# A change to a kernel

A Trainium2 kernel in Tile for eight cores. Each change is traced through the code before it is run; then its result is given, and at the end why.

## The inputs

From the reference program:

~~~python
D_MODEL = 1024
BATCH = 1
SEQ = 512
DEPTH = 1
D_MIX = D_MODEL
D_CONV = 512
N_CONV_GROUPS = 8
CONV_WIDTH = 3
N_HEADS = 8
HEAD_DIM = 64
D_ATTN = N_HEADS * HEAD_DIM
D_IN = 3 * D_CONV + 3 * D_ATTN
MOBA_BLOCK = 256
MOBA_TOPK = 3
Q_CHUNK = 64
N_GROUPS = 4
EXPERTS_PER_GROUP = 8
N_EXPERTS = N_GROUPS * EXPERTS_PER_GROUP
TOP_K_INNER = 2
D_EXPERT = 512
DISPATCH_BLOCK = 256
PLE_DIM = 256
LN_EPS = 1e-5
DEEPNORM_ALPHA = (2 * DEPTH) ** 0.25
DEEPNORM_BETA = (8 * DEPTH) ** -0.25
kernel_name = "hymba_conv_moba_hmoe_deepnorm"
_drawn_inputs = setup_float32
def setup_float32(seed: int = 0) -> dict:
    key = jax.random.key(0)
    ks = jax.random.split(key, 20)
    f32 = jnp.float32
    nrm = lambda k, shape, sc: jax.random.normal(k, shape, f32) * sc
    L = DEPTH
    return {
        "x": nrm(ks[0], (BATCH, SEQ, D_MODEL), 1.0),
        "p": nrm(ks[1], (DEPTH, BATCH, SEQ, PLE_DIM), 1.0),
        "w_in": nrm(ks[2], (L, D_MODEL, D_IN), D_MODEL ** -0.5),
        "w_conv": nrm(ks[3], (L, CONV_WIDTH, D_CONV), CONV_WIDTH ** -0.5),
        "w_out": nrm(ks[4], (L, D_MIX, D_MODEL), D_MIX ** -0.5 * DEEPNORM_BETA),
        "ln1_g": 1.0 + nrm(ks[5], (L, D_MODEL), 0.02),
        "ln1_b": nrm(ks[6], (L, D_MODEL), 0.02),
        "w_router_g": nrm(ks[7], (L, D_MODEL, N_GROUPS), D_MODEL ** -0.5),
        "b_router_g": nrm(ks[8], (L, N_GROUPS), 0.01),
        "w_router_e": nrm(ks[9], (L, D_MODEL, N_EXPERTS), D_MODEL ** -0.5),
        "b_router_e": nrm(ks[10], (L, N_EXPERTS), 0.01),
        "w_gate": nrm(ks[11], (L, N_EXPERTS, D_MODEL, D_EXPERT), D_MODEL ** -0.5),
        "w_up": nrm(ks[12], (L, N_EXPERTS, D_MODEL, D_EXPERT), D_MODEL ** -0.5),
        "w_down": nrm(ks[13], (L, N_EXPERTS, D_EXPERT, D_MODEL), D_EXPERT ** -0.5 * DEEPNORM_BETA),
        "w_ple_gate": nrm(ks[14], (L, D_MODEL, D_MODEL), D_MODEL ** -0.5),
        "w_ple_proj": nrm(ks[15], (L, PLE_DIM, D_MODEL), PLE_DIM ** -0.5 * DEEPNORM_BETA),
        "ln2_g": 1.0 + nrm(ks[16], (L, D_MODEL), 0.02),
        "ln2_b": nrm(ks[17], (L, D_MODEL), 0.02),
    }
def setup_float32(seed=0):
    import zlib
    import numpy as np
    out = dict(_drawn_inputs(seed))
    spreads = {}
    factors = {'b_router_g': 21.743, 'b_router_e': 8.0, 'ln2_g': 8.181, 'ln2_b': 8.22}
    for name, (base, spread) in spreads.items():
        noise = np.random.default_rng([zlib.crc32(name.encode()), seed]).standard_normal(out[name].shape)
        drawn = base * np.exp(spread * noise) if base else spread * noise
        out[name] = __import__('jax').numpy.asarray(drawn.astype(out[name].dtype))
    for name, factor in factors.items():
        out[name] = (out[name] * factor).astype(out[name].dtype)
    return out
def setup_inputs():
    return {k: jnp.asarray(v).astype(jnp.bfloat16) for k, v in setup_float32(0).items()}
~~~

## The kernel

This version passes the check below. Parts that the changes do not touch are left out, as marked.

~~~python
import math
import concourse.bass as bass
from concourse import mybir
from concourse.kernels.custom_comms.operand import DstId, get_peer_info, remote_transfer
from concourse.libnrt import ArmIdentity
BF = mybir.dt.bfloat16
F32 = mybir.dt.float32
I32 = mybir.dt.int32
U32 = mybir.dt.uint32
ALU = mybir.AluOpType
ACT = mybir.ActivationFunctionType
AX = mybir.AxisListType
G = [list(range(8))]
ALPHA = 2.0 ** 0.25
EPS = 1e-5
CAP = 64
DEPTH = 6
BATCH_A = 15
BATCH_B = 7
BATCH_C = 2
WARM_RS1 = 0
WARM_ROUTER = 3
WARM_WALL = 6
NEG = -1.0e30
CORES = ("core_a", "core_b", "hbm")
def input_shard_spec():
    return {
        "w_gate": (None, CORES, None, None),
        "w_up": (None, CORES, None, None),
        "w_down": (None, CORES, None, None),
        "w_ple_gate": (None, None, CORES),
        "w_ple_proj": (None, None, CORES),
    }
def kernel(tc, ins, outs):
# ... lines 35 to 40 left out
    def order(later, earlier, sync=False):
        later = getattr(later, "ins", later)
        earlier = getattr(earlier, "ins", earlier)
        cls = mybir.DependencyClass.Sync if sync else mybir.DependencyClass.NoSync
        tc.add_manual_dep(later, earlier.name, mybir.DependencyInfo(cls, mybir.DependencyReason.DATA), reason="order")
    with tc.sbuf_pool(name="big", bufs=1) as big, tc.sbuf_pool(name="wk", bufs=2) as wk:
        nc.scalar.preload_act_table_set("natural_log_exp_and_others")
        ones = big.tile([128, 128], BF, name="ones")
        nc.gpsimd.memset(ones[:], 1.0)
        ident = big.tile([128, 128], BF, name="ident")
        nc.gpsimd.affine_select(
            out=ident[:], in_=ones[:], pattern=[[-1, 128]], compare_op=ALU.is_equal, fill=0.0, base=0, channel_multiplier=1
        )
        zer = big.tile([128, 512], BF, name="zer")
        nc.vector.memset(zer[:], 0.0)
        cmask = big.tile([128, 128], BF, name="cmask")
        nc.gpsimd.affine_select(
            out=cmask[:], in_=zer[:, 0:128], pattern=[[-1, 128]], compare_op=ALU.is_ge, fill=NEG, base=0, channel_multiplier=1
        )
        triu = big.tile([128, 128], BF, name="triu")
        nc.gpsimd.affine_select(
            out=triu[:], in_=ones[:], pattern=[[1, 128]], compare_op=ALU.is_gt, fill=0.0, base=0, channel_multiplier=-1
        )
        iotas = big.tile([128, 64], BF, name="iotas")
        nc.gpsimd.iota(iotas[:], pattern=[[1, 64]], base=1, channel_multiplier=0, allow_small_or_imprecise_dtypes=True)
        hsel = big.tile([2, 128], BF, name="hsel")
        nc.gpsimd.affine_select(
            out=hsel[:].rearrange("h (g c) -> h g c", g=2),
            in_=ones[0:2, :].rearrange("h (g c) -> h g c", g=2),
            pattern=[[1, 2], [0, 64]],
            compare_op=ALU.is_equal,
            fill=0.0,
            base=0,
            channel_multiplier=-1,
        )
        iou = big.tile([64, 32], U32, name="iou")
        nc.gpsimd.iota(iou[:], pattern=[[1, 32]], base=0, channel_multiplier=0)
        pair = big.tile([128, 128], F32, name="pair")
        nc.vector.tensor_scalar(out=pair[:, 0:64], in0=ident[:, 0:64], scalar1=0.5, scalar2=None, op0=ALU.mult)
        nc.vector.scalar_tensor_tensor(
            out=pair[:, 0:64], in0=ident[:, 64:128], scalar=0.5, in1=pair[:, 0:64], op0=ALU.mult, op1=ALU.add
        )
        nc.vector.tensor_copy(out=pair[:, 64:128], in_=pair[:, 0:64])
        pairs = big.tile([128, 128], F32, name="pairs")
        nc.vector.tensor_copy(out=pairs[0:64, :], in_=pair[0:64, :])
        nc.vector.tensor_scalar(out=pairs[64:128, :], in0=pair[64:128, :], scalar1=-1.0, scalar2=None, op0=ALU.mult)
        sel = big.tile([128, 4, 64], BF, name="sel")
        nc.vector.memset(sel[:], 0.0)
        selr = big.tile([128, 16], F32, name="selr")
        nc.vector.tensor_reduce(
            out=selr[:], in_=ident[:].rearrange("p (r q) -> p q r", q=16), axis=AX.X, op=ALU.add
        )
        for t in range(4):
            nc.vector.tensor_copy(out=sel[:, t, t * 16 : t * 16 + 16], in_=selr[:])
        epst = big.tile([128, 1], F32, name="epst")
        nc.vector.memset(epst[:], EPS)
        lnat = big.tile([128, 1], F32, name="lnat")
        nc.vector.memset(lnat[:], math.log(ALPHA))
        def P(i):
            return tc.keep_in_program_order(i)
        def mm(*a, **k):
            return P(nc.tensor.matmul(*a, **k))
        def tr(*a, **k):
            return P(nc.tensor.transpose(*a, **k))
        part2 = big.tile([128, 4, 1024], BF, name="part2")
        xs = []
        for t in range(4):
            xt_ = big.tile([128, 1024], BF, name=f"x{t}", tag=f"x{t}")
            P(nc.sync.dma_start(out=xt_[:], in_=x[t * 128 : (t + 1) * 128, :]))
            xs.append(xt_)
        wi = big.tile([128, 8, 6, 64], BF, name="wi", tag="wi")
        w_in_v = w_in.rearrange("(k p) (s r c) -> p k s r c", p=128, s=6, r=8)
        for s in (3, 4, 5, 0, 2, 1):
            P(nc.sync.dma_start(out=wi[:, :, s, :], in_=w_in_v[:, :, s, bass.ds(pid, 1), :].squeeze(2)))
        wo = big.tile([128, 1024], BF, name="wo", tag="wo")
        w_out_v = w_out.rearrange("(g r c) d -> g r c d", g=2, r=8)
        for g in range(2):
            P(nc.sync.dma_start(out=wo[(1 - g) * 64 : (2 - g) * 64, :], in_=w_out_v[g, bass.ds(pid, 1), :, :].squeeze(0)))
        wcv = big.tile([128, 3], BF, name="wcv")
# ... lines 120 to 123 left out
        wcf = big.tile([128, 3], F32, name="wcf")
        nc.gpsimd.tensor_copy(out=wcf[0:64, :], in_=wcv[0:64, :])
        cdg = big.tile([128, 3, 64], BF, name="cdg")
        for j in range(3):
            nc.gpsimd.tensor_scalar(
                out=cdg[0:64, j, :],
                in0=ident[0:64, 0:64],
                scalar1=wcf[0:64, j : j + 1],
                scalar2=None,
                op0=ALU.mult,
            )
        gbr = big.tile([2, 4, 512], BF, name="gbr")
        for i, n in enumerate(("ln1_g", "ln1_b", "ln2_g", "ln2_b")):
            nc.gpsimd.dma_start(out=gbr[:, i, :], in_=ins[n][0].rearrange("(h d) -> h d", h=2))
        wre = big.tile([128, 2, 4, 32], BF, name="wre")
        wrg = big.tile([128, 2, 4, 4], BF, name="wrg")
# ... lines 140 to 142 left out
        wr = big.tile([128, 8, 40], BF, name="wr")
# ... lines 144 to 146 left out
        rb = big.tile([1, 40], BF, name="rb")
# ... lines 148 to 150 left out
        wga = big.tile([128, 4, 8, 512], BF, name="wga")
        wua = big.tile([128, 4, 8, 512], BF, name="wua")
        wda = big.tile([128, 4, 4, 1024], BF, name="wda")
        wg, wu, wd = ([w[:, e] for e in range(4)] for w in (wga, wua, wda))
        p_sb = big.tile([128, 4, 256], BF, name="p_sb")
        wpp = big.tile([128, 2, 128], BF, name="wpp")
        wpg = big.tile([128, 8, 128], BF, name="wpg")
        queue = []
        def pieces(tile_, src, n):
            k = tile_.shape[1]
            for i in range(n):
                sl = slice(i * k // n, (i + 1) * k // n)
                queue.append((tile_[:, sl, :], src[:, sl, :]))
        queue.append((wpp[:], ins["w_ple_proj"][0].rearrange("(p k) c -> p k c", k=2)))
# ... lines 165 to 171 left out
        for e in range(4):
            pieces(wg[e], ins["w_gate"][0, e].rearrange("(k p) f -> p k f", p=128), 4)
            pieces(wu[e], ins["w_up"][0, e].rearrange("(k p) f -> p k f", p=128), 4)
        for cs, n in ((slice(0, 512), 2), (slice(512, 768), 1), (slice(768, 1024), 1)):
            for e in range(4):
                src = ins["w_down"][0, e].rearrange("(k p) d -> p k d", p=128)
# ... lines 178 to 181 left out
        issued = []
        def weights(n, gate=None):
            for i in range(n):
                if not queue:
                    return
                dst, src = queue.pop(0)
                d = P(nc.sync.dma_start(out=dst, in_=src))
                if len(issued) >= DEPTH:
                    order(d, issued[-DEPTH], sync=True)
                if gate is not None and i == 0:
                    order(d, gate, sync=True)
                issued.append(d)
        weights(BATCH_A)
        pv_id = nc.vector.partition_id()
        pg_id = nc.gpsimd.partition_id()
        selx = big.tile([128, 4, 64], BF, name="selx")
# ... lines 198 to 200 left out
        xT = big.tile([128, 8, 512], BF, name="xT")
        qT = big.tile([64, 512], BF, name="qT")
        kT = big.tile([64, 512], BF, name="kT")
        v_sb = big.tile([128, 4, 64], BF, name="v_sb")
        mixT = big.tile([128, 512], BF, name="mixT")
        gb = {n: big.tile([128, 512], BF, name=n) for n in ("ln1_g", "ln1_b", "ln2_g", "ln2_b")}
        with tc.psum_pool(name="ps1", bufs=2) as ps:
            def warm1(n):
                wt = ps.tile([128, 512], F32, name="wt1", tag="po", bufs=1)
                for i in range(n):
                    mm(wt[:], lhsT=zer[:, 0:128], rhs=zer[:], start=(i == 0), stop=(i == n - 1))
            warm1(5)
            for t in range(4):
                pta = ps.tile([128, 5, 128], BF, name="xta", tag="tp")
                ptb = ps.tile([128, 3, 128], BF, name="xtb", tag="mm")
# ... lines 216 to 220 left out
            def project(outs_, k0, k1):
                for k in range(k0, k1):
                    for half, (ap, s) in enumerate(outs_):
                        mm(
                            ap[half * 64 : half * 64 + 64, :],
                            lhsT=wi[:, k, s, :],
                            rhs=xT[:, k, :],
                            start=(k == 0),
                            stop=(k == 7),
                        )
            pq = ps.tile([128, 512], F32, name="pq", tag="tp")
            pk = ps.tile([128, 512], F32, name="pk", tag="tp")
# ... lines 233 to 235 left out
            scA = ps.tile([128, 512], F32, name="scA", tag="scA", bufs=1)
            scB = ps.tile([128, 512], F32, name="scB", tag="scB", bufs=1)
            scC = ps.tile([128, 256], F32, name="scC", tag="scC", bufs=1)
            sc = [scB[:, 384:512], scC[:, :], scB[:, 0:384], scA[:, :]]
            pr, ri = [None] * 4, [None] * 4
            def scores(t):
                n = (t + 1) * 128
                mm(sc[t], lhsT=qT[:, t * 128 : n], rhs=kT[:, 0:n], start=True, stop=False)
                mm(sc[t][:, t * 128 : n], lhsT=ident[:], rhs=cmask[:], start=False, stop=True)
            nms = [wk.tile([128, 1], F32, name=f"nm{t}") for t in range(4)]
            def row_max(t):
                P(nc.vector.tensor_reduce(out=nms[t][:], in_=sc[t], axis=AX.X, op=ALU.max, negate=True))
            def softmax(t):
                pr[t] = big.tile([128, (t + 1) * 128], BF, name=f"pr{t}")
                rs = wk.tile([128, 1], F32, name=f"rs{t}")
                P(
                    nc.scalar.activation(
                        out=pr[t][:], in_=sc[t], func=ACT.Exp, bias=nms[t][:], scale=1.0, accum_out=rs[:]
                    )
                )
                r = wk.tile([128, 1], F32, name=f"ri{t}")
                P(nc.vector.reciprocal(out=r[:], in_=rs[:]))
                ri[t] = big.tile([128, 128], BF, name=f"dg{t}")
                P(nc.vector.tensor_scalar(out=ri[t][:], in0=ident[:], scalar1=r[:], scalar2=None, op0=ALU.mult))
            pTs_ = [None] * 4
            def probs_t(t, tag):
                ptp = ps.tile([128, 4, 128], F32, name="ptp", tag=tag, bufs=1 if tag == "scB" else 2)
                for kb in range(t + 1):
                    mm(ptp[:, kb, :], lhsT=pr[t][:, kb * 128 : (kb + 1) * 128], rhs=ri[t][:], start=True, stop=True)
                pT = big.tile([128, 4, 128], BF, name=f"pT{t}")
                if t < 1:
                    P(nc.vector.tensor_copy(out=pT[:, 0 : t + 1, :], in_=ptp[:, 0 : t + 1, :]))
                else:
                    P(nc.scalar.copy(out=pT[:, 0 : t + 1, :], in_=ptp[:, 0 : t + 1, :]))
                pTs_[t] = pT
            def values(t):
                n = (t + 1) * 128
                for kb in range(t + 1):
                    mm(
                        po[0:64, t * 128 : n],
                        lhsT=v_sb[:, kb, :],
                        rhs=pTs_[t][:, kb, :],
                        start=(kb == 0),
                        stop=(kb == t),
                    )
            pvT = ps.tile([128, 512], F32, name="pvT", tag="mm")
            pcb = ps.tile([128, 512], F32, name="pcb", tag="mm")
# ... lines 283 to 290 left out
            vT = big.tile([64, 512], BF, name="vT")
            P(nc.scalar.copy(out=vT[:], in_=pvT[0:64, :]))
            cbs = big.tile([128, 512], F32, name="cbs", tag="fc")
            P(nc.scalar.copy(out=cbs[64:128, :], in_=pcb[64:128, :]))
            pch = ps.tile([128, 512], F32, name="pch", tag="po", bufs=1)
            pcc = ps.tile([128, 512], F32, name="pcc", tag="tp")
# ... lines 297 to 299 left out
            ccs = big.tile([64, 512], F32, name="ccs", tag="fb")
            u = big.tile([64, 514], BF, name="u")
            nc.vector.memset(u[:, 0:2], 0.0)
            for g in range(2):
                cs = slice(g * 256, (g + 1) * 256)
                P(nc.scalar.copy(out=ccs[:, cs], in_=pcc[64:128, cs]))
                P(
                    nc.vector.tensor_tensor(
                        out=u[:, g * 256 + 2 : g * 256 + 258], in0=pch[0:64, cs], in1=ccs[:, cs], op=ALU.mult
                    )
                )
            pvt = ps.tile([128, 4, 64], BF, name="pvt", tag="scA", bufs=1)
# ... lines 312 to 317 left out
            yc = [ps.tile([128, 256], F32, name=f"yc{g}", tag=("scC", "tp")[g], bufs=(1, 2)[g]) for g in range(2)]
            for g in range(2):
                cs = slice(g * 256, (g + 1) * 256)
                for j in range(3):
                    mm(
# ... lines 323 to 328 left out
                P(
                    nc.vector.tensor_tensor(
                        out=mixT[64:128, cs], in0=yc[g][64:128, :], in1=cbs[64:128, cs], op=ALU.mult
                    )
                )
            po = ps.tile([128, 512], F32, name="po", tag="po", bufs=1)
            for t in (3, 2, 0, 1):
                values(t)
            for g in range(2):
                cs = slice(g * 256, (g + 1) * 256)
                P(nc.scalar.copy(out=mixT[0:64, cs], in_=po[0:64, cs]))
        ps_cm = tc.psum_pool(name="ps2", bufs=2, reuse_waits="tile")
        ps = ps_cm.__enter__()
        def warm(n, cols=512):
            if n == 0:
                return
            wt = ps.tile([128, 512], F32, name="wt", tag="b")
            for i in range(n):
                mm(wt[:, 0:cols], lhsT=zer[:, 0:128], rhs=zer[:, 0:cols], start=(i == 0), stop=(i == n - 1))
        part1 = big.tile([128, 4, 1024], BF, name="part1")
        rs1 = big.tile([128, 4, 1024], BF, name="rs1")
        for h in range(2):
            for t in range(4):
                if t < 2:
                    pm = ps.tile([128, 512], F32, name="pm", tag="b")
                else:
                    pm = ps.tile([128, 512], F32, name="pm", tag="c", bufs=3)
                mm(pm[:], lhsT=mixT[:, t * 128 : (t + 1) * 128], rhs=wo[:, h * 512 : (h + 1) * 512], start=True, stop=True)
                dst = part1[:, t, h * 512 : (h + 1) * 512]
                if t % 2 == 0:
                    last_pm = nc.vector.tensor_scalar(out=dst, in0=pm[:], scalar1=1.0 / ALPHA, scalar2=None, op0=ALU.mult)
                else:
                    last_pm = nc.scalar.mul(out=dst, in_=pm[:], mul=1.0 / ALPHA)
        PIECES1 = ((0, 0, 512), (1, 0, 256), (1, 256, 256))
        PIECES2 = ((0, 0, 512), (1, 0, 256), (1, 256, 128), (1, 384, 128))
        mark = big.tile([1, 8], F32, name="mark")
        marks = iter(range(8))
        def marker():
            i = next(marks)
            return P(nc.gpsimd.memset(mark[:, i : i + 1], 0.0))
        def send_partial(c, src, dst, i, piece):
            h, c0, n = piece
            return c.remote_dma_broadcast_einops(
                dst[:, :, h * 512 + c0 : h * 512 + c0 + n],
                src[:, :, h * 512 + c0 : h * 512 + c0 + n],
                remote_sem=c.sems[i],
                rearrange="R (S p) t c -> S (R p) t c",
                sizes={"t": 4, "p": 16},
            )
        def wait_partials(c, dst, i, piece, tot):
            h, c0, n = piece
            c.wait_inc(c.sems[i], tot, acquire=[dst[:, :, h * 512 + c0 : h * 512 + c0 + n]])
        def sum_partials(dst, piece, acc, start=False):
            h, c0, n = piece
            rows = slice(h * 64, (h + 1) * 64)
            for cs, z in acc:
                c1, c2 = max(c0, cs.start), min(c0 + n, cs.stop)
                for t in range(4 if c1 < c2 else 0):
                    mm(
                        z[rows, c1 - cs.start : c2 - cs.start],
                        lhsT=sel[:, t, :],
                        rhs=dst[:, t, h * 512 + c1 : h * 512 + c2],
                        start=(start and t == 0),
                        stop=(t == 3 and c2 == cs.stop),
                    )
        def layer_norm(z, g, b, dst, wa, wb):
            st = wk.tile([128, 4, 6], F32, name="st")
            for cs, t in z:
                for k in range(cs.start // 128, cs.stop // 128):
                    c1 = k * 128 - cs.start
                    P(nc.vector.bn_stats(out=st[:, k, :], in_=t[:, c1 : c1 + 128]))
            mv = wk.tile([128, 2], F32, name="mv")
            nc.vector.bn_aggr(out=mv[:], in_=st[:])
            pp = ps.tile([128, 3], F32, name="pp", tag="sm", bufs=1)
            warm(wa)
            mm(pp[:, 0:2], lhsT=pair[:], rhs=mv[:], start=True, stop=True)
            mm(pp[:, 2:3], lhsT=pairs[:], rhs=mv[:, 0:1], start=True, stop=True)
            warm(wb)
            ms = wk.tile([128, 3], F32, name="ms")
            nc.vector.tensor_copy(out=ms[:], in_=pp[:])
            var = wk.tile([128, 1], F32, name="var")
            nc.vector.scalar_tensor_tensor(
                out=var[:], in0=ms[:, 2:3], scalar=ms[:, 2:3], in1=ms[:, 1:2], op0=ALU.mult, op1=ALU.add
            )
            lv = wk.tile([128, 1], F32, name="lv")
            nc.scalar.activation(out=lv[:], in_=var[:], func=ACT.Ln, bias=epst[:], scale=ALPHA * ALPHA)
            rstd = wk.tile([128, 1], F32, name="rstd")
            nc.scalar.activation(out=rstd[:], in_=lv[:], func=ACT.Exp, scale=-0.5, bias=lnat[:])
            a = big.tile([128, 512], F32, name="za", tag="fa")
            for cs, t in z:
                nc.vector.scalar_tensor_tensor(
                    out=a[:, cs], in0=t[:], scalar=ms[:, 0:1], in1=g[:, cs], op0=ALU.subtract, op1=ALU.mult
                )
            for dc, cs in dst:
                nc.vector.scalar_tensor_tensor(
                    out=dc, in0=a[:, cs], scalar=rstd[:], in1=b[:, cs], op0=ALU.mult, op1=ALU.add
                )
            return a, rstd
        def broadcast_gb(i, n):
            pgb = ps.tile([128, 512], F32, name="pgb", tag="b")
            mm(pgb[:], lhsT=hsel[:], rhs=gbr[:, i, :], start=True, stop=True)
            if i == 0:
                nc.vector.tensor_copy(out=gb[n][:], in_=pgb[:])
            else:
                P(nc.scalar.copy(out=gb[n][:], in_=pgb[:]))
        def base(acc, rhs, rows=slice(0, 128), start=False):
            for cs, z in acc:
                mm(z[rows, :], lhsT=ident[:, 0 : rows.stop - rows.start], rhs=rhs[:, cs], start=start, stop=False)
        def accumulators(spec):
            return [(cs, ps.tile([128, cs.stop - cs.start], F32, name="acc", tag=g, bufs=n)) for cs, g, n in spec]
        ACC1 = ((slice(0, 256), "acc0", 1), (slice(256, 512), "acc1", 1))
        acc1 = accumulators(ACC1)
        with tc.collective(replica_groups=G, shared_outs=[rs1[:]], sems=len(PIECES1)) as c:
            tot = [send_partial(c, part1, rs1, i, piece) for i, piece in enumerate(PIECES1)]
            weights(BATCH_B, marker())
            for c0 in range(2):
                for t in range(4):
                    for h in range(2):
                        mm(
                            acc1[c0][1][h * 64 : (h + 1) * 64, :],
                            lhsT=selx[:, t, :],
                            rhs=xs[t][:, h * 512 + c0 * 256 : h * 512 + c0 * 256 + 256],
# ... lines 451 to 455 left out
            pTs = big.tile([128, 2, 4, 128], BF, name="pTs")
            pTp = ps.tile([128, 2, 4, 128], BF, name="pTp", tag="sm", bufs=1)
# ... lines 458 to 461 left out
            for i, piece in enumerate(PIECES1):
                wait_partials(c, rs1, i, piece, tot[i])
                sum_partials(rs1, piece, acc1)
        x1b = big.tile([128, 512], BF, name="x1b")
        ppj = ps.tile([128, 4, 128], F32, name="ppj", tag="c", bufs=3)
# ... lines 467 to 469 left out
        pjs = big.tile([128, 4, 128], F32, name="pjs", tag="fc")
        P(nc.scalar.mul(out=pjs[:], in_=ppj[:], mul=0.5 / ALPHA))
        a1, rstd1 = layer_norm(acc1, gb["ln1_g"], gb["ln1_b"], [(x1b[:], slice(0, 512))], 3, 2)
        broadcast_gb(2, "ln2_g")
        broadcast_gb(3, "ln2_b")
        every = big.tile([128, 2, 4, 512], BF, name="every", tag="wi")
        wall = big.tile([128, 4, 32], BF, name="wall")
        plr = big.tile([128, 8, 128], BF, name="plr")
# ... lines 478 to 481 left out
        for h in range(2):
            got = c.remote_dma_broadcast_einops(
                every[:, h, :, :],
                x1b[h * 64 : (h + 1) * 64, :],
                remote_sem=c.sems[(0, 3)[h]],
                repeat="R (t p) c -> S (R p) t c",
# ... lines 488 to 491 left out
        x1Tp = ps.tile([128, 4, 128], BF, name="x1Tp", tag="sm", bufs=1)
        x1v = x1b[:].rearrange("p (q j) -> p j q", j=4)
        for j in range(4):
            tr(x1Tp[:, j, :], x1v[:, j, :], ident[:])
        warm(2)
        x1To = big.tile([128, 4, 128], BF, name="x1To")
        nc.vector.tensor_copy(out=x1To[:], in_=x1Tp[:])
        pl = ps.tile([64, 40], F32, name="pl", tag="sm", bufs=1)
        mm(pl[:], lhsT=ones[0:1, 0:64], rhs=rb[:], start=True, stop=False)
        for k in range(8):
            h, j = k // 4, k % 4
            mm(pl[:], lhsT=x1To[:, j, h * 64 : (h + 1) * 64], rhs=wr[:, k, :], start=False, stop=(k == 7))
        gtop = big.tile([64, 8], F32, name="gtop")
        nc.vector.max(out=gtop[:], in_=pl[:, 32:40])
        ngm = big.tile([64, 1], F32, name="ngm")
        nc.vector.tensor_scalar(out=ngm[:], in0=gtop[:, 0:1], scalar1=-1.0, scalar2=None, op0=ALU.mult)
        ge = big.tile([64, 4], F32, name="ge")
        gs = big.tile([64, 1], F32, name="gs")
        nc.scalar.activation(out=ge[:], in_=pl[:, 32:36], func=ACT.Exp, bias=ngm[:], scale=1.0, accum_out=gs[:])
        gidx = big.tile([64, 8], U32, name="gidx")
        nc.vector.max_index(out=gidx[:], in_max=gtop[:], in_values=pl[:, 32:40])
        pen = big.tile([64, 4], F32, name="pen")
# ... lines 514 to 516 left out
        ml = big.tile([64, 4, 8], F32, name="ml")
        nc.vector.scalar_tensor_tensor(
# ... lines 519 to 521 left out
            in1=pl[:, 0:32].rearrange("p (g e) -> p g e", g=4),
            op0=ALU.mult,
            op1=ALU.add,
        )
        mlf = ml[:].rearrange("p g e -> p (g e)")
        etop = big.tile([64, 8], F32, name="etop")
        nc.vector.max(out=etop[:], in_=mlf)
        eidx = big.tile([64, 8], U32, name="eidx")
        nc.vector.max_index(out=eidx[:], in_max=etop[:], in_values=mlf)
        e2 = big.tile([64, 1], F32, name="e2")
        e2i = nc.scalar.activation(out=e2[:], in_=etop[:, 0:1], func=ACT.Exp, bias=etop[:, 1:2], scale=-1.0)
        eq = big.tile([64, 2, 32], F32, name="eq")
# ... lines 534 to 539 left out
        dn = big.tile([64, 1], F32, name="dn")
        gate_op = nc.vector.tensor_scalar(out=dn[:], in0=e2[:], scalar1=1.0, scalar2=gs[:], op0=ALU.add, op1=ALU.mult)
        wt1 = big.tile([64, 32], F32, name="wt1")
        nc.vector.scalar_tensor_tensor(
            out=wt1[:], in0=eq[:, 1], scalar=e2[:], in1=eq[:, 0], op0=ALU.mult, op1=ALU.add
        )
        rdn = big.tile([64, 1], F32, name="rdn")
        nc.vector.reciprocal(out=rdn[:], in_=dn[:])
        wtok = big.tile([64, 32], BF, name="wtok")
        wtok_op = nc.vector.tensor_scalar(out=wtok[:], in0=wt1[:], scalar1=rdn[:], scalar2=None, op0=ALU.mult)
        n = c.remote_dma_broadcast_einops(
            wall[:],
# ... lines 552 to 558 left out
        def wait_tokens(h):
            c.wait_inc(c.sems[(0, 3)[h]], tot[h], acquire=[every[:, h, :, :]])
        x1T = xT
        def transpose_tokens(h, g):
            pt = ps.tile([128, 4, 256], BF, name="x1tp", tag="cb"[h], bufs=(3, 2)[h])
            for t in range(2):
                src = every[:, h, g * 2 + t, :].rearrange("p (q j) -> p j q", j=4)
                for j in range(4):
                    tr(pt[:, j, t * 128 : (t + 1) * 128], src[:, j, :], ident[:])
            eng = nc.vector.tensor_copy if (h, g) == (1, 0) else nc.scalar.copy
            return P(eng(out=x1T[:, h * 4 : h * 4 + 4, g * 256 : (g + 1) * 256], in_=pt[:]))
        pgt = ps.tile([128, 4, 128], F32, name="pgt", tag="acc0", bufs=1)
        def ple_gate(t):
            for k in range(8):
                mm(
                    pgt[:, t, :],
                    lhsT=x1T[:, k, t * 128 : (t + 1) * 128],
                    rhs=wpg[:, k, :],
                    start=(k == 0),
                    stop=(k == 7),
                )
# ... lines 580 to 587 left out
        mask = big.tile([128, 4, 4], BF, name="mask")
        nc.vector.tensor_scalar(
            out=mask[:], in0=wall[:, :, bass.ds(pv_id * 4, 4)], scalar1=0.0, scalar2=None, op0=ALU.is_gt
        )
        wsel = big.tile([128, 4, 4], F32, name="wsel")
        nc.gpsimd.tensor_scalar(
            out=wsel[:], in0=wall[:, :, bass.ds(pg_id * 4, 4)], scalar1=1.0 / ALPHA, scalar2=None, op0=ALU.mult
        )
        ppos = ps.tile([128, 4, 4], F32, name="ppos", tag="sm", bufs=1)
        mm(ppos[:], lhsT=triu[:], rhs=mask[:], start=True, stop=False)
        for t in range(3):
            mm(
# ... lines 600 to 605 left out
        sb = big.tile([128, 16], BF, name="sb")
        maskf = mask[:].rearrange("p t e -> p (t e)")
        pposf = ppos[:].rearrange("p t e -> p (t e)")
        nc.vector.scalar_tensor_tensor(out=sb[:], in0=pposf, scalar=1.0, in1=maskf, op0=ALU.add, op1=ALU.mult)
        ple_gate(1)
        ple_gate(2)
        ple_gate(3)
        order(nc.scalar.preload_act_table_set("silu_and_others"), ev3)
        slot = big.tile([128, 16], F32, name="slot")
        cmx = big.tile([1, 1], F32, name="cmx")
        cnt = big.tile([1, 1], I32, name="cnt")
        def dispatch():
            disp = big.tile([128, 4, 256], BF, name="disp", tag="x0")
            for g in range(2):
                P(
                    nc.vector.tensor_tensor(
                        out=disp[:, :, g * 128 : (g + 1) * 128].rearrange("p t (e s) -> p t e s", e=2),
                        in0=iotas[:].unsqueeze(1).unsqueeze(1).broadcast_to([128, 4, 2, 64]),
                        in1=sb[:]
                        .rearrange("p (t e) -> p t e", t=4)[:, :, g * 2 : g * 2 + 2]
                        .unsqueeze(3)
                        .broadcast_to([128, 4, 2, 64]),
                        op=ALU.is_equal,
                    )
                )
            dw = big.tile([128, 4, 256], BF, name="dw", tag="x1")
            nc.gpsimd.tensor_tensor(
                out=dw[:].rearrange("p t (e s) -> p (t e) s", e=4),
                in0=disp[:].rearrange("p t (e s) -> p (t e) s", e=4),
                in1=wsel[:].rearrange("p t e -> p (t e)").unsqueeze(2).broadcast_to([128, 16, 64]),
                op=ALU.mult,
            )
            return disp, dw
        def combine_weights(dw, cw):
            cwp = ps.tile([128, 2, 4, 128], BF, name="cwp", tag="sm", bufs=1)
            for pr_ in range(2):
                for t in range(4):
                    tr(cwp[:, pr_, t, :], dw[:, t, pr_ * 128 : (pr_ + 1) * 128], ident[:])
            nc.vector.tensor_copy(out=cw[:], in_=cwp[:])
        disp, dw = dispatch()
        nc.vector.scalar_tensor_tensor(out=slot[:], in0=pposf, scalar=1.0, in1=maskf, op0=ALU.add, op1=ALU.mult)
        mall = big.tile([128, 4, 32], BF, name="mall")
        nc.vector.tensor_scalar(out=mall[:], in0=wall[:], scalar1=0.0, scalar2=None, op0=ALU.is_gt)
        xe = part1[:, 0:2, :].rearrange("p a (k s) -> p (a k) s", s=256)
        pls = big.tile([128, 4, 128], BF, name="pls")
        hid = big.tile([128, 4, 4, 64], BF, name="hid")
        cw = big.tile([128, 2, 4, 128], BF, name="cw")
        def experts():
            for g in range(2):
                for kk in range(2):
                    pg = ps.tile([128, 4, 128], F32, name="pg", tag="c", bufs=3)
# ... lines 657 to 671 left out
                if g == 0:
                    sgm = big.tile([128, 4, 128], F32, name="sgm", tag="fb")
                    P(nc.scalar.activation(out=sgm[:], in_=pgt[:], func=ACT.Tanh, scale=0.5))
            P(
                nc.vector.scalar_tensor_tensor(
                    out=pls[:], in0=sgm[:], scalar=1.0, in1=pjs[:], op0=ALU.add, op1=ALU.mult
                )
            )
# ... lines 680 to 686 left out
            for e in range(4):
                pgu = ps.tile([128, 2, 4, 64], F32, name="pgu", tag="b")
# ... lines 689 to 698 left out
                sg = wk.tile([128, 4, 64], F32, name="sg")
                nc.scalar.activation(out=sg[:], in_=pgu[:, 0], func=ACT.Silu)
                nc.vector.tensor_tensor(out=hid[:, e], in0=sg[:], in1=pgu[:, 1], op=ALU.mult)
                if e == 0:
                    combine_weights(dw, cw)
            return n_ple
        ysb = part1[:, 2:4, :]
        def down(pr_, cs):
            n = cs.stop - cs.start
            py = ps.tile([128, 512], F32, name="py", tag="c", bufs=3)
            for j in range(2):
                for f in range(4):
                    mm(
                        py[j * 64 : (j + 1) * 64, 0:n],
                        lhsT=hid[:, pr_ * 2 + j, f, :],
                        rhs=wd[pr_ * 2 + j][:, f, cs],
                        start=(f == 0),
                        stop=(f == 3),
                    )
            if pr_ == 0:
                P(nc.vector.tensor_copy(out=ysb[:, pr_, cs], in_=py[:, 0:n]))
            else:
                P(nc.scalar.copy(out=ysb[:, pr_, cs], in_=py[:, 0:n]))
        n_ple = experts()
        x1f = big.tile([128, 512], F32, name="x1f", tag="wo")
        P(nc.gpsimd.tensor_scalar(out=x1f[:], in0=a1[:], scalar1=rstd1[:], scalar2=None, op0=ALU.mult))
        P(nc.gpsimd.tensor_tensor(out=x1f[:], in0=x1f[:], in1=gb["ln1_b"][:], op=ALU.add))
        rlo = big.tile([128, 512], BF, name="rlo")
        P(nc.gpsimd.tensor_tensor(out=rlo[:], in0=x1f[:], in1=x1b[:], op=ALU.subtract))
        c.wait_inc(c.sems[2], n_ple, acquire=[plr[0:64]])
        cc_.__exit__(None, None, None)
        ACC2 = ((slice(0, 256), "acc0", 1), (slice(256, 384), "acc1", 1), (slice(384, 512), "b", 2))
        acc2 = accumulators(ACC2[0:2])
        with tc.collective(replica_groups=G, shared_outs=[rs1[:]], sems=len(PIECES2)) as c:
            tot = []
            def columns(i):
                h, c0, n = PIECES2[i]
                return slice(h * 512 + c0, h * 512 + c0 + n), n
            def downs(c0, c1):
                for pr_ in range(2):
                    down(pr_, slice(c0, c1))
            def combine(i):
                cs, n = columns(i)
                for t in range(4):
                    if t < 2:
                        pc = ps.tile([128, 512], F32, name="pc", tag="b")
                    else:
                        pc = ps.tile([128, 512], F32, name="pc", tag="c", bufs=3)
                    for pr_ in range(2):
                        mm(pc[:, 0:n], lhsT=cw[:, pr_, t, :], rhs=ysb[:, pr_, cs], start=(pr_ == 0), stop=(pr_ == 1))
                    if t % 2 == 1:
                        ev = P(nc.scalar.copy(out=part2[:, t, cs], in_=pc[:, 0:n]))
                    else:
                        P(nc.vector.tensor_copy(out=part2[:, t, cs], in_=pc[:, 0:n]))
                tot.append(send_partial(c, part2, rs1, i, PIECES2[i]))
                return ev
            downs(0, 512)
            def base_plr(acc):
                for g in range(2):
                    half = plr[:, g * 4 : g * 4 + 4, :].rearrange("p r c -> p (r c)")
                    base(acc, half, slice(g * 64, (g + 1) * 64), start=True)
            base_plr(acc2)
            combine(0)
            downs(512, 768)
            base(acc2, x1b[:])
            combine(1)
            downs(768, 1024)
            base(acc2, rlo[:])
            combine(2)
            ev = combine(3)
            order(nc.scalar.preload_act_table_set("natural_log_exp_and_others"), ev)
            pcnt = ps.tile([128, 32], F32, name="pcnt", tag="sm", bufs=1)
            for t in range(4):
                mm(pcnt[:], lhsT=ones[:], rhs=mall[:, t, :], start=(t == 0), stop=(t == 3))
            nc.vector.tensor_reduce(out=cmx[:], in_=pcnt[0:1, :], axis=AX.X, op=ALU.max)
            nc.vector.tensor_copy(out=cnt[:], in_=cmx[:])
            last = accumulators(ACC2[2:])
            base_plr(last)
            base(last, x1b[:])
            base(last, rlo[:])
            acc2 += last
            for i, piece in enumerate(PIECES2):
                wait_partials(c, rs1, i, piece, tot[i])
                sum_partials(rs1, piece, acc2)
        def residual_norm(z):
            ob = [big.tile([128, 256], BF, name=f"ob{c}") for c in range(2)]
            dst = [(ob[c][:], slice(c * 256, (c + 1) * 256)) for c in range(2)]
            layer_norm(z, gb["ln2_g"], gb["ln2_b"], dst, 0, 0)
            return ob
        fin = part1
        OUT_PIECES = ((0, 0, 0, 2), (0, 0, 2, 2), (1, 0, 0, 4), (0, 256, 0, 4), (1, 256, 0, 4))
        def write_out():
            for h, c0, t0, nt in OUT_PIECES:
                ts, cs = slice(t0, t0 + nt), slice(h * 512 + c0, h * 512 + c0 + 256)
                nc.sync.dma_start(out=out[0].rearrange("(t q) d -> q t d", q=128)[:, ts, cs], in_=fin[:, ts, cs])
        def rank_of(arm):
            return arm.logical % 8
        by_logical = {}
        for k in range(512):
            a = ArmIdentity(k, n=512)
            by_logical[(a.node_id_4, a.logical)] = a
        def route(arm):
            home = by_logical[(arm.node_id_4, arm.logical - rank_of(arm))]
            return get_peer_info(arm.pa, home.pa)
        ob = residual_norm(acc2)
        with tc.collective(replica_groups=G, shared_outs=[part1[:]], sems=len(OUT_PIECES) + 1) as c:
            for arm in tc.SwitchCoreId([mybir.EngineType.Pool], n=512):
                to = route(arm)
                r = rank_of(arm)
                engines = [i for i in range(16) if to.peer_dma_mask >> i & 1]
                for g, (h, c0, t0, nt) in enumerate(OUT_PIECES):
                    n = len(engines) // nt
                    c.remote_dma_fused(
                        [
                            remote_transfer(
                                dst_ids=[DstId(rid=to.peer_routing_id, pnc=to.peer_pid)],
                                dma_engine_mask=sum(1 << k for k in engines[i * n : (i + 1) * n]),
                                remote_sem=c.sems[g].sem,
                                src=ob[c0 // 256][h * 64 + t * 16 : h * 64 + t * 16 + 16, :],
                                dst=fin[r * 16 : (r + 1) * 16, t, h * 512 + c0 : h * 512 + c0 + 256],
                            )
                            for i, t in enumerate(range(t0, t0 + nt))
                        ]
                    )
                if r == 0:
                    senders = [by_logical[(arm.node_id_4, arm.logical + r)] for r in range(8)]
                    for g, (h, c0, t0, nt) in enumerate(OUT_PIECES):
                        c.wait_inc(
                            c.sems[g],
                            sum(bin(route(a).peer_dma_mask).count("1") for a in senders),
                            acquire=[part1[:, t0 : t0 + nt, h * 512 + c0 : h * 512 + c0 + 256]],
                        )
            passed = c.remote_sem_update_broadcast(c.sems[-1]).ins
            c.wait_inc(c.sems[-1], passed.remote_sem_inc(), acquire=[every[:]], block_collective=True)
            write_out()
        nmax = nc.values_load(cnt[:, :], min_val=0, max_val=512)
        with tc.If(nmax > CAP):
            nc.vector.memset(part2[:], 0.0)
            with tc.For_i(0, (nmax - 1) // CAP, 1):
                nc.vector.tensor_scalar(out=slot[:], in0=slot[:], scalar1=-float(CAP), scalar2=None, op0=ALU.add)
                nc.vector.tensor_copy(out=sb[:], in_=slot[:])
                disp2, dw2 = dispatch()
                cw2 = big.tile([128, 4, 2, 128], BF, name="cw2", tag="x2")
                cwp2 = ps.tile([128, 2, 4, 128], BF, name="cwp2", tag="sm", bufs=1)
                for pr_ in range(2):
                    for t in range(4):
                        tr(cwp2[:, pr_, t, :], dw2[:, t, pr_ * 128 : (pr_ + 1) * 128], ident[:])
                nc.vector.tensor_copy(out=cw2[:].rearrange("p t a q -> p a t q"), in_=cwp2[:])
                hid2 = big.tile([128, 4, 4, 64], BF, name="hid2", tag="x3")
                for h in range(2):
                    with tc.For_i(0, 4, 1) as j:
                        pg = ps.tile([128, 256], F32, name="pg2", tag="c", bufs=3)
                        for t in range(4):
                            mm(
                                pg[:],
                                lhsT=every[:, h, t, bass.ds(j * 128, 128)],
                                rhs=disp2[:, t, :],
                                start=(t == 0),
                                stop=(t == 3),
                            )
                        nc.vector.tensor_copy(out=xe[:, bass.ds(j + h * 4, 1), :].squeeze(1), in_=pg[:])
                with tc.For_i(0, 4, 1) as e:
                    with tc.For_i(0, 4, 1) as f:
                        pgu = ps.tile([128, 2, 64], F32, name="pgu2", tag="b")
                        for j, w in ((0, wga), (1, wua)):
                            for k in range(8):
                                mm(
                                    pgu[:, j, :],
                                    lhsT=w[:, bass.ds(e, 1), k, bass.ds(f * 128, 128)].squeeze(1),
                                    rhs=xe[:, k, bass.ds(e * 64, 64)],
                                    start=(k == 0),
                                    stop=(k == 7),
                                )
                        sg = wk.tile([128, 64], F32, name="sg2")
                        nc.scalar.activation(out=sg[:], in_=pgu[:, 0, :], func=ACT.Exp, scale=-1.0)
                        nc.vector.tensor_scalar(out=sg[:], in0=sg[:], scalar1=1.0, scalar2=None, op0=ALU.add)
                        nc.vector.reciprocal(out=sg[:], in_=sg[:])
                        nc.vector.tensor_tensor(out=sg[:], in0=sg[:], in1=pgu[:, 0, :], op=ALU.mult)
                        nc.vector.tensor_tensor(
                            out=hid2[:, bass.ds(e, 1), bass.ds(f, 1), :].rearrange("p a b c -> p (a b c)"),
                            in0=sg[:],
                            in1=pgu[:, 1, :],
                            op=ALU.mult,
                        )
                ysb2 = xe[:, 0:4, :].rearrange("p (a k) s -> p a (k s)", a=2)
                for h in range(2):
                    for pr_ in range(2):
                        py = ps.tile([128, 512], F32, name="py2", tag="c", bufs=3)
# ... lines 887 to 896 left out
                    with tc.For_i(0, 4, 1) as t:
                        pc = ps.tile([128, 512], F32, name="pc2", tag="c", bufs=3)
# ... lines 899 to 909 left out
            with tc.collective(replica_groups=G, shared_outs=[every[:]], sems=1) as c:
# ... lines 911 to 917 left out
                c.wait_inc(c.sems[0], n, acquire=[every[:]])
            acc3 = accumulators([(cs, "c", 3) for cs, _, _ in ACC2])
            for piece in PIECES1:
                sum_partials(sums, piece, acc3, start=True)
            z3 = []
            for (cs, z), (_, more) in zip(acc2, acc3):
                z3.append((cs, big.tile([128, cs.stop - cs.start], F32, name=f"z3{cs.start}")))
# ... lines 925 to 927 left out
            with tc.collective(replica_groups=G, shared_outs=[part1[:]], sems=1) as c:
# ... lines 929 to 940 left out
                write_out()
        ps_cm.__exit__(None, None, None)
~~~

## The check

Each version is built for the chip and then run in the instruction-level simulator with its race detector on. The run must end, and the outputs must be finite and agree with the reference within bounds. A version can fail by a data race, a semaphore race, a deadlock, NaN or inf, wrong values, a read of memory that it has not written, or a refusal by the build. The simulator fills memory that was never written with NaN and refuses most reads of bytes that still belong to an earlier tile. Tile gives a tile its slot at its first write; tiles of one tag take their slots in the order in which the code first writes them, while other ready work may be reordered; a deadlock over slots is found when the kernel is built.

## Change 1, to the kernel above

~~~diff
--- before.py
+++ after.py
@@ -81,9 +81,9 @@
             out=pair[:, 0:64], in0=ident[:, 64:128], scalar=0.5, in1=pair[:, 0:64], op0=ALU.mult, op1=ALU.add
         )
         nc.vector.tensor_copy(out=pair[:, 64:128], in_=pair[:, 0:64])
-        pairs = big.tile([128, 128], F32, name="pairs")
-        nc.vector.tensor_copy(out=pairs[0:64, :], in_=pair[0:64, :])
-        nc.vector.tensor_scalar(out=pairs[64:128, :], in0=pair[64:128, :], scalar1=-1.0, scalar2=None, op0=ALU.mult)
+        sgn = big.tile([128, 1], F32, name="sgn")
+        nc.vector.memset(sgn[0:64], 1.0)
+        nc.vector.memset(sgn[64:128], -1.0)
         sel = big.tile([128, 4, 64], BF, name="sel")
         nc.vector.memset(sel[:], 0.0)
         selr = big.tile([128, 16], F32, name="selr")
@@ -397,12 +397,12 @@
                 for k in range(cs.start // 128, cs.stop // 128):
                     c1 = k * 128 - cs.start
                     P(nc.vector.bn_stats(out=st[:, k, :], in_=t[:, c1 : c1 + 128]))
-            mv = wk.tile([128, 2], F32, name="mv")
-            nc.vector.bn_aggr(out=mv[:], in_=st[:])
-            pp = ps.tile([128, 3], F32, name="pp", tag="sm", bufs=1)
+            mv = wk.tile([128, 3], F32, name="mv")
+            nc.vector.bn_aggr(out=mv[:, 0:2], in_=st[:])
+            nc.vector.tensor_tensor(out=mv[:, 2:3], in0=mv[:, 0:1], in1=sgn[:], op=ALU.mult)
+            pp = ps.tile([128, 3], F32, name="pp", tag="b")
             warm(wa)
-            mm(pp[:, 0:2], lhsT=pair[:], rhs=mv[:], start=True, stop=True)
-            mm(pp[:, 2:3], lhsT=pairs[:], rhs=mv[:, 0:1], start=True, stop=True)
+            mm(pp[:], lhsT=pair[:], rhs=mv[:], start=True, stop=True)
             warm(wb)
             ms = wk.tile([128, 3], F32, name="ms")
             nc.vector.tensor_copy(out=ms[:], in_=pp[:])
@@ -727,8 +727,8 @@
         P(nc.gpsimd.tensor_tensor(out=rlo[:], in0=x1f[:], in1=x1b[:], op=ALU.subtract))
         c.wait_inc(c.sems[2], n_ple, acquire=[plr[0:64]])
         cc_.__exit__(None, None, None)
-        ACC2 = ((slice(0, 256), "acc0", 1), (slice(256, 384), "acc1", 1), (slice(384, 512), "b", 2))
-        acc2 = accumulators(ACC2[0:2])
+        ACC2 = ((slice(0, 256), "acc0", 1), (slice(256, 384), "acc1", 1), (slice(384, 512), "sm", 1))
+        acc2 = accumulators(ACC2)
         with tc.collective(replica_groups=G, shared_outs=[rs1[:]], sems=len(PIECES2)) as c:
             tot = []
             def columns(i):
@@ -767,16 +767,11 @@
             combine(2)
             ev = combine(3)
             order(nc.scalar.preload_act_table_set("natural_log_exp_and_others"), ev)
-            pcnt = ps.tile([128, 32], F32, name="pcnt", tag="sm", bufs=1)
+            pcnt = ps.tile([128, 32], F32, name="pcnt", tag="b")
             for t in range(4):
                 mm(pcnt[:], lhsT=ones[:], rhs=mall[:, t, :], start=(t == 0), stop=(t == 3))
             nc.vector.tensor_reduce(out=cmx[:], in_=pcnt[0:1, :], axis=AX.X, op=ALU.max)
             nc.vector.tensor_copy(out=cnt[:], in_=cmx[:])
-            last = accumulators(ACC2[2:])
-            base_plr(last)
-            base(last, x1b[:])
-            base(last, rlo[:])
-            acc2 += last
             for i, piece in enumerate(PIECES2):
                 wait_partials(c, rs1, i, piece, tot[i])
                 sum_partials(rs1, piece, acc2)
~~~

### Trace

1. The hunks, in the diff's order.
   - Constants: `pairs` [128,128] F32 is removed. `sgn` [128,1] F32 is added, with two vector memsets on partitions 0-63 and 64-127.
   - `layer_norm`: `mv` grows to 3 columns. `bn_aggr` writes columns 0:2 and a new vector `tensor_tensor` writes column 2. `pp` moves from tag `sm` (1 slot) to tag `b` (2 slots). Two matmuls become one.
   - `ACC2`: the third accumulator moves from tag `b` to tag `sm`, 1 slot. `acc2` is now built from all three entries.
   - `pcnt` moves from `sm` to `b`. The `last` block is removed.

2. Is `sgn` written completely before its first read, and is the new multiply legal? `nc.vector.memset(sgn[0:64], 1.0)` and `nc.vector.memset(sgn[64:128], -1.0)` cover all 128 partitions of the single column. The multiply reads `mv[:, 0:1]` and `sgn[:]`, both SBUF F32 starting at partition 0, and writes `mv[:, 2:3]`, a disjoint column. Both inputs start in one quadrant, so the Vector hazard that the Trainium skill describes for two SBUF inputs does not arise. Tile orders `bn_aggr`, the multiply and the matmul through `mv`. No unwritten byte is read.

3. Does the single matmul give the same third column? `pair` holds 0.5 where p mod 64 equals m mod 64. The old `pairs` was `pair` with rows 64-127 negated, so its column was 0.5·mean(p) − 0.5·mean(p+64). Now `mv[:,2]` holds +mean on the lower rows and −mean on the upper rows, and `pair` sums them to the same difference. Shapes are lhsT [128,128], rhs [128,3], out [128,3]. `ms[:, 2:3]` is squared afterwards, as before. No other printed line names `pairs`. The values agree.

4. Can `pp` in tag `b` block against `warm`? In the first norm `warm(3)` writes a `wt` in `b`, then `pp` takes its slot at its matmul, then `warm(2)` writes another `wt`. With two slots, `pp` holds one and the second `wt` takes the slot of the first `wt`, which needs only earlier tensor work to finish. `pp` is freed by the `ms` copy, and `broadcast_gb` follows. In the second norm `warm(0)` returns at once. Nothing waits on a later instruction.

5. Do the PSUM banks fit? Pool `ps2` has `b` 2, `c` 3, `sm` 1, `acc0` 1 and `acc1` 1, which is 8 banks. The third accumulator takes 128 columns of F32, 512 bytes, in the existing `sm` bank. No tag is added.

6. Does the third accumulator get its sums complete? Previously `last` received `base_plr`, `base(x1b)` and `base(rlo)` late. Now `base_plr(acc2)`, `base(acc2, x1b[:])` and `base(acc2, rlo[:])` loop over all three entries. `base_plr` sets `start=True` once per 64-row half, which is two quadrants of that bank, and nothing else shares the bank. For slice 384:512, `PIECES2` piece (0,0,512) gives rows 0-63 four matmuls, and piece (1,384,128) gives rows 64-127 the rest. `stop` falls at c2 = 512 both times. Sums are complete.

7. Is `sm` free when the third accumulator is first written? Its predecessor on the main path is `cwp` from `combine_weights(dw, cw)`, called at `e == 0` inside `experts()`. The transposes write it and `nc.vector.tensor_copy(out=cw[:], in_=cwp[:])` reads it, all before `downs(0, 512)`. The lines left out of `experts` show no tag, but the printed copy releases `cwp`. `pcnt`, formerly the next `sm` tile, is now in `b`, where by then the `pc` tiles are drained by their copies into `part2`. The straight path up to the first output therefore proceeds.

8. Who is the next writer of `sm` after the accumulator? The branch `with tc.If(nmax > CAP)` is built whatever the run-time count is. In its `For_i` body stands `cwp2 = ps.tile([128, 2, 4, 128], BF, name="cwp2", tag="sm", bufs=1)`, and `tr(cwp2[:, pr_, t, :], ...)` is its first write. With one slot, that write needs the release of `acc2[2]`.

9. When is `acc2[2]` released? Its release depends on all its accessors. `residual_norm(acc2)` reads it before the branch: `bn_stats` and the `scalar_tensor_tensor` into `a`. Is that the last read? After the loop, still in the branch, stands `for (cs, z), (_, more) in zip(acc2, acc3):`, which builds `z3` tiles of the widths of `ACC2`. Lines 925-927 are left out, but the loop unpacks `z` from `acc2` beside `more`, the extra sums from the overflow passes. `acc3` is placed in tag `c`, not in `acc0`, `acc1` or `sm`, which fits `acc2` still being live there. The loop has no evident purpose for `z` except reading it.

10. The cycle, traced with the slot count: `sm` has 1 slot, owned by `acc2[2]` (columns 384:512). The `cwp2` transposes wait for that slot. The slot is freed only after the read of `z` for cs 384:512. That read stands after the `For_i` containing `cwp2`. An instruction inside the `If` cannot be moved out of it, and a tile written before the `If` and read inside it keeps its slot until the `If` ends. Before the change `acc2[2]` sat in `b`: `pgu2` could use the other of the two slots, and `cwp2` found `sm` empty after `pp`. That spare slot does not exist in `sm`.

11. Other users inside the branch: `pgu2` and the second-norm `pp` have both `b` slots, and `pg2`, `py2`, `pc2` and `acc3` remain in `c`. `acc0` and `acc1` have no writer there. Only `cwp2` collides.

12. Weighing: the arithmetic, bank count, initialisation and main-path reuse hold. The one fault is slot ownership of `sm` across the overflow branch. It does not depend on the run-time token count, since slots are assigned while the whole program is built. The small doubt is the unprinted body that should read `z`. The forecast is a deadlock over the `sm` slot, found at the build.

Verdict before the run: it deadlocks (chance of passing: 6 in 100).

### Result

The version deadlocked.

~~~text
concourse.bass_interp.DeadlockException: Deadlock detected!
Tile cwp2_4319 (needed by I-4279, BassTileLoopBlock from kernel.py::832) is waiting for a slot of tag 'sm' of pool 'ps2' (bufs=1); all of that tag's slots are held by acc_1168.
If the tiles on a line above must be live at the same time, raise bufs= for their tag or give some of them another tag.
Core 0, ins I-4485, InstRemoteDMABroadcastHostgenTriggerAnt from kernel.py::905 deadlocked waiting for instruction I-4346, InstMatmult from kernel.py::102 to complete in instruction I-4485
Core 0, ins I-4485, InstRemoteDMABroadcastHostgenTriggerAnt from kernel.py::905 deadlocked waiting for instruction I-4361, InstMatmult from kernel.py::102 to complete in instruction I-4485
Core 0, ins I-4487, InstRemoteDMABroadcastHostgenTriggerAnt from kernel.py::906 deadlocked waiting for instruction I-4484, InstTensorTenso
~~~

## Trying a fix

Steps 8 to 10 found it: cwp2_4319 is their `cwp2`, acc_1168 their `acc2[2]`, and bufs=1 their single `sm` slot. A repair must give `cwp2` another bank. Tag `b` is idle there, holds its one-bank size, and leaves the early accumulator in `sm`.

~~~diff
--- before.py
+++ after.py
@@ -835,5 +835,5 @@
                 disp2, dw2 = dispatch()
                 cw2 = big.tile([128, 4, 2, 128], BF, name="cw2", tag="x2")
-                cwp2 = ps.tile([128, 2, 4, 128], BF, name="cwp2", tag="sm", bufs=1)
+                cwp2 = ps.tile([128, 2, 4, 128], BF, name="cwp2", tag="b")
                 for pr_ in range(2):
                     for t in range(4):
~~~

With `cwp2` in `b`, no printed line of the branch asks for `sm`, so `acc2[2]` can live until its last read. The `pc`, `pcnt` and `pp` tiles of `b` are drained by then, and its two slots serve `cwp2` and `pgu2`. The pool stays at 8 banks. The risk is a left-out line of the branch that takes `sm`, or a fault which the deadlock hid; both look small. Chance of passing: 88 in 100.

The patched version passed the check.

The run confirms that moving `cwp2` off `sm` ends the deadlock and that the change's other hunks pass beside it, though none was run alone; the patched version was not run on a chip. It is a cure: the wait itself is gone, and the early third accumulator stays in `sm`. The try's "must give `cwp2` another bank" is too strict: the kernel before the change left `sm` to `cwp2` by keeping the third accumulator in `b`. The patch is one repair, and it is the one that was run. The printed lines show no second place to mend.

## Why change 1 failed

The deciding rule comes from Tile: a tile waits at its first write until its tag has a released slot, and a tile is released only after its last accessor. Before the change the third accumulator sat in `b`, and `cwp2` found `sm` released by the second norm's `pp`, which had followed `pcnt` there. The build stops while the instructions are being ordered, so no program exists and nothing reaches a chip.

The trace in hindsight. Steps 8 to 10 decided it. Step 9 rested on left-out lines for the read of `z`; the hold that the message reports supports it.

Step 10's "`cwp2` found `sm` empty after `pp`" holds: in the first kernel the `ms` copy released `pp` before `cwp2`. Step 11's conclusion that only `cwp2` collides holds, and the patched version agrees.

The patched version, which keeps `pp` and `pcnt` in `b` and the third accumulator in `sm`, bears out steps 4, 6 and 7 on them.

To carry over. When a tile with a long life moves to another tag, list every tile of that tag that the code first writes after the moved tile, up to its last access or the end of the `If` or loop around that access, conditional blocks and loops included. The tag's remaining slots must serve all of them whose first write cannot wait for the moved tile's release, and a one-slot tag has none left.
